# A change to a kernel

A Trainium2 kernel in Tile. Each change is traced through the code before it is run; then its result is given, and at the end why.

## The inputs

From the reference program:

~~~python
D_MODEL = 1024
BATCH = 1
SEQ = 512
DEPTH = 1
D_PLE = 256
EPS = 1e-6
GLA_HEADS = 4
GLA_DK = 64
GLA_DV = 128
GLA_LOWRANK = 16
GLA_TAU = 16.0
GLA_CHUNK = 64
GLA_QK = GLA_HEADS * GLA_DK
GLA_V = GLA_HEADS * GLA_DV
CONV_WIDTH = D_MODEL // 2
CONV_K = 3
D_MIX = GLA_V + CONV_WIDTH
IN_SPLIT_SIZES = (GLA_QK, GLA_QK, GLA_V, GLA_V, GLA_LOWRANK, CONV_WIDTH, CONV_WIDTH, CONV_WIDTH)
D_IN = sum(IN_SPLIT_SIZES)
IN_SPLIT_POINTS = tuple(int(c) for c in np.cumsum(IN_SPLIT_SIZES)[:-1])
N_GROUPS = 4
EXPERTS_PER_GROUP = 4
N_EXPERTS = N_GROUPS * EXPERTS_PER_GROUP
TOP_K = 2
D_EXPERT = D_MODEL // 2
kernel_name = "hymba_gla_shortconv_hiermoe_ple"
_drawn_inputs = setup_inputs
def setup_inputs(seed: int = 0) -> dict:
    key = jax.random.key(seed)
    ks = jax.random.split(key, 24)
    f32 = jnp.float32
    def nrm(k, shape, scale):
        return jax.random.normal(k, shape, f32) * scale
    def gain(k, shape):
        return 1.0 + 0.02 * jax.random.normal(k, shape, f32)
    L = DEPTH
    return {
        "x": nrm(ks[0], (BATCH, SEQ, D_MODEL), 1.0),
        "p": nrm(ks[1], (DEPTH, BATCH, SEQ, D_PLE), 1.0),
        "g_mix": gain(ks[2], (L, D_MODEL)),
        "w_in": nrm(ks[3], (L, D_MODEL, D_IN), D_MODEL ** -0.5),
        "w_gla_gate": nrm(ks[4], (L, GLA_LOWRANK, GLA_QK), GLA_LOWRANK ** -0.5),
        "b_gla_gate": nrm(ks[5], (L, GLA_QK), 0.1),
        "g_gla_out": gain(ks[6], (L, GLA_DV)),
        "w_conv": nrm(ks[7], (L, CONV_K, CONV_WIDTH), CONV_K ** -0.5),
        "w_out": nrm(ks[8], (L, D_MIX, D_MODEL), D_MIX ** -0.5),
        "g_moe": gain(ks[9], (L, D_MODEL)),
        "w_group": nrm(ks[10], (L, D_MODEL, N_GROUPS), D_MODEL ** -0.5),
        "b_group": nrm(ks[11], (L, N_GROUPS), 0.01),
        "w_router": nrm(ks[12], (L, D_MODEL, N_EXPERTS), D_MODEL ** -0.5),
        "b_router": nrm(ks[13], (L, N_EXPERTS), 0.01),
        "w_exp_gate": nrm(ks[14], (L, N_EXPERTS, D_MODEL, D_EXPERT), D_MODEL ** -0.5),
        "w_exp_up": nrm(ks[15], (L, N_EXPERTS, D_MODEL, D_EXPERT), D_MODEL ** -0.5),
        "w_exp_down": nrm(ks[16], (L, N_EXPERTS, D_EXPERT, D_MODEL), D_EXPERT ** -0.5),
        "g_ple": gain(ks[17], (L, D_MODEL)),
        "w_ple_gate": nrm(ks[18], (L, D_MODEL, D_MODEL), D_MODEL ** -0.5),
        "w_ple_proj": nrm(ks[19], (L, D_PLE, D_MODEL), D_PLE ** -0.5),
        "g_final": gain(ks[20], (D_MODEL,)),
    }
def setup_inputs(seed=0):
    import zlib
    import numpy as np
    out = dict(_drawn_inputs(seed))
    spreads = {}
    factors = {'b_gla_gate': 2.73,
     'g_gla_out': 5.081,
     'g_moe': 3.58,
     'b_group': 4.377,
     'b_router': 8.0,
     'g_ple': 8.0,
     'g_final': 2.952}
    for name, (base, spread) in spreads.items():
        noise = np.random.default_rng([zlib.crc32(name.encode()), seed]).standard_normal(out[name].shape)
        drawn = base * np.exp(spread * noise) if base else spread * noise
        out[name] = __import__('jax').numpy.asarray(drawn.astype(out[name].dtype))
    for name, factor in factors.items():
        out[name] = (out[name] * factor).astype(out[name].dtype)
    return out
~~~

## The kernel

This version passes the check below. Parts that the changes do not touch are left out, as marked.

~~~python
from contextlib import ExitStack
import concourse.bass as bass
import concourse.tile as tile
from concourse import mybir
from concourse.masks import make_identity
from concourse._compat import with_exitstack
F32 = mybir.dt.float32
F32R = mybir.dt.float32r
BF16 = mybir.dt.bfloat16
I32 = mybir.dt.int32
U8 = mybir.dt.uint8
AF = mybir.ActivationFunctionType
OP = mybir.AluOpType
AX = mybir.AxisListType
PSUM = bass.MemoryType.PSUM
P = 128
S = 512
D = 1024
NT = S // P
NK = D // P
# ... lines 21 to 25 left out
NE = 16
# ... lines 27 to 29 left out
DPLE = 256
EPS = 1e-6
OUT_OF_RANGE = 4096.0
CAP = 96
# ... lines 34 to 44 left out
class Stream:
    def __init__(self, nc, pool, cap):
        self.nc, self.hl, self.cap, self.rest, self.held = nc, pool, cap, 0, []
        self.free, self.specs, self.loaded, self.ready, self.live = [], [], [], [], 0
# ... lines 49 to 51 left out
    def add(self, src, r0, nk, c0, cn, c1=None, c1n=0, gain=None):
        self.specs.append((src, r0, nk, c0, cn, c1, c1n, gain))
    def slot(self, cols, dt=F32):
        at = self.free.pop(0)
        return at, at[0].tile([P, cols], dt, tag=at[1], name=at[1])
    def give(self, at):
        if len(self.held) < self.rest:
            self.held.append(at)
        else:
            while len(self.held) > self.rest:
                self.free.append(self.held.pop(0))
            self.free.append(at)
        self.load()
    def load(self, n=99, parts=1, eng=None):
        eng = eng or self.nc.sync
        while n and self.free and self.specs:
# ... lines 68 to 72 left out
            src, r0, nk, c0, cn, c1, c1n, gain = spec
            w = cn + c1n
            at, raw = self.slot(nk * w)
            v = raw.rearrange("p (k c) -> p k c", k=nk)
            rows = src[r0:r0 + nk * P, :].rearrange("(k p) c -> p k c", p=P)
            for i in range(parts):
                ks = slice(nk // parts * i, nk // parts * (i + 1))
                eng.dma_start(v[:, ks, :cn], rows[:, ks, c0:c0 + cn])
                if c1n:
                    eng.dma_start(v[:, ks, cn:], rows[:, ks, c1:c1 + c1n])
            self.loaded += [(raw, nk // 2, w, 0, None, gain), (raw, nk // 2, w, 1, at, gain)]
    def split(self, hi=None, lo=None, eng=None, later=False):
        eng = eng or self.nc.vector
        raw, n, w, i, at, gain = self.loaded.pop(0)
# ... lines 87 to 89 left out
        rw = raw[:, n * w * i:n * w * (i + 1)]
        los = []
        if gain is None:
            self.nc.scalar.copy(hi, rw)
            los.append(lambda: eng.tensor_sub(lo, rw, hi.bitcast(F32)))
        else:
            for j in range(n):
                c_, g_ = slice(j * w, (j + 1) * w), gain[:, n * i + j:n * i + j + 1]
                self.nc.scalar.activation(hi[:, c_], rw[:, c_], AF.Copy, scale=g_)
                los.append(lambda c_=c_, g_=g_: eng.scalar_tensor_tensor(
                    lo[:, c_], rw[:, c_], g_, hi[:, c_].bitcast(F32), op0=OP.mult, op1=OP.subtract))
        self.ready.append([(hi[:, j * w:(j + 1) * w], lo[:, j * w:(j + 1) * w]) for j in range(n)])
        def rest():
            for lo_ in los:
                lo_()
            if at is not None:
                self.give(at)
# ... lines 107 to 115 left out
    def take(self):
        if not self.ready:
            assert self.live < self.cap
            self.pump()
        return self.ready.pop(0)
# ... lines 121 to 123 left out
def hymba_layer(ctx, tc, x, p, g_mix, w_in, w_gla_gate, b_gla_gate, g_gla_out, w_conv, w_out,
# ... lines 125 to 128 left out
    p, w_in, w_out = p[0, 0], w_in[0], w_out[0]
    ve, se, pe, ge, sy = nc.vector, nc.scalar, nc.tensor, nc.gpsimd, nc.sync
    ctx.enter_context(tc.manual_schedule())
    def pool(stack, name, bufs, **kw):
        return stack.enter_context(tc.tile_pool(name=name, bufs=bufs, **kw))
    consts = pool(ctx, "consts", 1)
    small = pool(ctx, "small", 4)
    ring = pool(ctx, "ring", 1)
    hlp = pool(ctx, "hlp", 6)
# ... lines 138 to 144 stand in the diff
    def aux_ps(name):
        return psa.tile([P, HALF], F32, tag="aux", name=name)
    def half(i):
        return slice(i * HALF, (i + 1) * HALF)
    def tok(t):
        return slice(t * P, (t + 1) * P)
    W = Stream(nc, hlp, 6)
    def add_columns(src, c0, c1=None, c1n=0, gain=None):
        for i in range(2):
            W.add(src, HALF * i, 4, c0, HALF, c1, c1n, gain if gain is None else gain[:, 4 * i:4 * i + 4])
    xt = [ring.tile([P, 2 * D], F32, tag=f"x{i}", name=f"xs{i}") for i in range(2)]
    def X(t):
        return xt[t // 2][:, (t % 2) * D:(t % 2 + 1) * D]
    ident = consts.tile([P, P], F32, name="ident")
    ones = consts.tile([P, P], F32, name="ones")
    neghalf = consts.tile([P, 1], F32, name="neghalf")
    epst = consts.tile([P, 1], F32, name="epst")
    gmoe = consts.tile([P, D], F32, name="gmoe")
    cst = consts.tile([P, 40], F32, name="cst")
    wr = consts.tile([P, NK, 20], F32, name="wr")
    brt = consts.tile([P, 20], F32, name="brt")
    lg = consts.tile([P, NT, 20], F32, name="lg")
    later = consts.tile([P, 5, 4, 4], U8, name="later")
    ohg = consts.tile([P, NT, NG], F32, name="ohg")
# ... lines 169 to 175 stand in the diff
    def make_routing():
        small_i = dict(allow_small_or_imprecise_dtypes=True)
        ge.iota(iota1, pattern=[[1, CAP]], base=1, channel_multiplier=0, **small_i)
        ge.iota(vals[:, :, :, 0], pattern=[[0, NT], [0, NE]], base=0, channel_multiplier=1, **small_i)
        ge.iota(vals[:, :, :, 1], pattern=[[P, NT], [0, NE]], base=-int(OUT_OF_RANGE), channel_multiplier=0, **small_i)
        ge.memset(onesb, 1.0)
        ge.affine_select(trib, onesb, pattern=[[1, P]], compare_op=OP.is_gt, fill=0.0, base=0, channel_multiplier=-1)
        ge.memset(later, 0.0)
        for j in range(4):
            ge.memset(later[:, :, j, j:], 1.0)
    def norm_rows(v, junk, name):
        s2 = small.tile([P, 2], F32, tag="s2", name="s2" + name)
        se.activation(junk[0], v[:, :HALF], AF.Square, scale=D ** -0.5, accum_out=s2[:, 0:1])
        ve.scalar_tensor_tensor(junk[1], v[:, HALF:], 1.0 / D, v[:, HALF:], op0=OP.mult, op1=OP.mult,
                                accum_out=s2[:, 1:2])
        m = small.tile([P, 1], F32, tag="ms", name="ms" + name)
        ve.scalar_tensor_tensor(m, s2[:, 0:1], EPS, s2[:, 1:2], op0=OP.add, op1=OP.add)
        r = small.tile([P, 1], F32, tag="rstd", name="rs" + name)
        ge.tensor_tensor(r, m, neghalf, op=OP.pow)
        return r
    def bcast(dst, vec, n, eng=ge):
# ... lines 197 to 200 left out
    mc = pool(mx, "mc", 1)
# ... lines 202 to 204 left out
    def t2k(name, dt=F32):
        return t2.tile([P, HALF], dt, tag="t2", name=name)
    def txk(name, dt=F32):
        return tx.tile([P, HALF], dt, tag="tx", name=name)
    hTh = hp.tile([P, NK, S], F32R, name="hTh")
    hTl = hp.tile([P, NK, S], F32R, name="hTl")
    gmix = cst[:, 0:8]
    add_columns(w_in, 512, 1536, 16, gain=gmix)
    for c0 in (0, 2064, 2576, 1024, 1552):
        add_columns(w_in, c0, gain=gmix)
    for ci in range(2):
        add_columns(w_out, HALF * ci)
    def load_x(t):
# ... lines 218 to 224 stand in the diff
        n = vec.shape[-1] // P
        eng.dma_start(rows[r0:r0 + n, :], vec[0].rearrange("(k p) -> k p", p=P))
    load_row(se, 0, g_mix)
    se.preload_act_table_set("natural_log_exp_and_others")
    W.free += [(ring, f"raw{i}") for i in range(3)]
    W.load(1, 2)
    load_x(1)
    W.load(1, 2)
    load_x(2)
    load_x(3)
    for r0, vec in ((8, b_gla_gate), (10, g_gla_out), (23, g_moe), (31, g_ple)):
        load_row(sy, r0, vec)
    sy.dma_start(rows[11:23, :], w_conv[0].rearrange("j (i p) -> (j i) p", p=P))
    sy.dma_start(wg, w_gla_gate[0])
    W.load()
    make_identity(nc, ident)
    ge.memset(neghalf, -0.5)
    ve.memset(ones, 1.0)
    ge.memset(epst, EPS)
    def small_loads():
        ge.dma_start(wr[:, :, 0:4], w_group[0].rearrange("(k p) c -> p k c", p=P))
        ge.dma_start(wr[:, :, 4:20], w_router[0].rearrange("(k p) c -> p k c", p=P))
        bcast(brt[:, 0:4], b_group[0], 4)
        bcast(brt[:, 4:20], b_router[0], 16)
        bcast(gmoe, g_moe[0], D)
    bgla, ggla, wcv = cst[:, 8:10], cst[:, 10:11], cst[:, 11:23]
    def make_cst(a, b_):
        pt = aux_ps(f"pt_rows{a}")
        pe.transpose(pt[:, :b_], rows[:b_, :], ident[:b_, :b_])
        ve.tensor_copy(cst[:, a:b_], pt[:, a:b_])
    def warm(n, pw):
        for _ in range(n):
            pe.matmul(pw[:, :P], ones, ones, start=True, stop=True)
    pw = mm_ps("pw")
    def fold_gain():
        for k in range(NK):
            ge.tensor_scalar(wr[:, k, :], wr[:, k, :], cst[:, 23 + k:24 + k], None, op0=OP.mult)
    xn, rin = {}, {}
    def norm_in(t):
        xn[t] = junk = [txk(f"xn{t}_{i}") for i in range(2)]
        rin[t] = norm_rows(X(t)[:, :], junk, f"mix{t}")
    def scale_in(t):
        junk, r = xn[t], rin[t]
        se.mul(junk[0], X(t)[:, half(0)], r)
        ve.tensor_scalar(junk[1], X(t)[:, half(1)], r, None, op0=OP.mult)
    def tr_in(t):
        for i in range(2):
            pk = aux_ps(f"pk{t}_{i}")
            for k in range(4):
                pe.transpose(pk[:, tok(k)], xn[t][i][:, tok(k)], ident)
            pv = pk.rearrange("p (k t) -> p k t", k=4)
            dh, dl = hTh[:, 4 * i:4 * i + 4, tok(t)], hTl[:, 4 * i:4 * i + 4, tok(t)]
            se.copy(dh, pv)
            ve.tensor_sub(dl, pv, dh.bitcast(F32))
    masks = {b: mc.tile([P, P // 2], U8, name=f"mask{b}") for b in (1, 2, 4, 8, 16, 32, 64)}
    cmask = txk("cmask").rearrange("p (c t) -> p c t", t=P)
    def make_masks():
        mi, mj, mxo, mgt = (txk(f"mi{i}", I32)[:, :P] for i in range(4))
        ge.iota(mi, pattern=[[0, P]], base=0, channel_multiplier=1)
        ge.iota(mj, pattern=[[1, P]], base=0, channel_multiplier=0)
        ve.tensor_tensor(mxo, mi, mj, op=OP.bitwise_xor)
        ve.tensor_tensor(mgt, mj, mi, op=OP.is_gt)
        ve.tensor_tensor(mxo, mxo, mgt, op=OP.mult)
        for b, m_ in masks.items():
            ve.tensor_scalar(m_.rearrange("p (n b) -> p n b", b=b),
                             mxo.rearrange("p (n u b) -> p n u b", u=2, b=b)[:, :, 1, :], float(b), None, op0=OP.is_ge)
        ge.memset(cmask, 1.0)
        ge.memset(cmask[:, :, 0:1], 0.0)
    vt = []
    aT = txk("aT")[:RANK, :]
    at_ = [mc.tile([P, RANK], F32, name=f"at{t}") for t in range(NT)]
    def va_mm(t, pp, ks):
        for k in ks:
            wh, wl = va[k]
            for n, (a, b_) in enumerate(((hTh, wh), (hTh, wl), (hTl, wh))):
                for i in range(2):
                    pe.matmul(pp[i][:, :264], a[:, k, tok(t)], b_[:, i * 264:(i + 1) * 264],
                              start=(k + n == 0), stop=(k == NK - 1 and n == 2))
    def va_out(t, pp):
        v_ = t2k(f"v{t}")
        ve.tensor_copy(at_[t], pp[1][:, 248:264])
        se.copy(v_[:, :264], pp[0][:, :264])
        ve.tensor_copy(v_[:, 264:], pp[1][:, :248])
# ... lines 308 to 310 left out
    pp = {}
# ... lines 312 to 353 left out
    def proj_steps(names, done):
        ws, dst = [], []
        def step(k):
# ... lines 357 to 360 left out
            wh, wl = ws[k]
# ... lines 362 to 383 left out
        se.activation(ab, pz, AF.Abs, bias=bgla[:, pr:pr + 1])
# ... lines 385 to 387 left out
        se.activation(ab, ab, AF.Exp, scale=-1.0)
        se.activation(ab, ab, AF.Ln, bias=ones[:, 0:1])
# ... lines 390 to 441 left out
    def scores(b, cc):
        R = qz[lv.index(b) % 2]
        pl = aux_ps(f"pl{b}_{cc}").rearrange("p (c h t) -> p c h t", c=2, t=64)
# ... lines 445 to 456 left out
        ge.tensor_tensor(qk[pr], qT[pr], kT[pr], op=OP.mult)
    def diag(cc):
        pd = aux_ps(f"pdg{cc}")
# ... lines 460 to 467 left out
        se.activation(e, cum[pr], AF.Exp, scale=1.0 / TAU)
# ... lines 469 to 472 left out
        se.activation(kdv, kdv, AF.Exp, scale=1.0 / TAU)
        kE.append(kdv)
    def state_mul(pr):
        e = qE[pr]
        El.append(mc.tile([P, NT], F32, name=f"el{pr}"))
# ... lines 478 to 488 left out
    to, po_ = [], {}
# ... lines 490 to 505 left out
    def state(c):
        pd = aux_ps(f"pd{c}")
# ... lines 508 to 523 left out
        se.activation(osq[c], pm, AF.Ln, scale=1.0 / DV, bias=epst)
        se.activation(osq[c], osq[c], AF.Exp, scale=-0.5)
    def o_out(c):
        ve.scalar_tensor_tensor(to[c], to[c], ggla, osq[c], op0=OP.mult, op1=OP.mult)
    gla = [lambda: (diag_mul(0), diag_mul(1), lev_sub(1)), lambda: (lev_sub(2), lev_exp(1)),
           lambda: (diag(0), lev_sub(4), lev_exp(2), lev_mul(1)), lambda: diag(1)]
    for j, b in enumerate(lv):
        def first(j=j, b=b):
# ... lines 532 to 552 left out
    def u_out(i, pj):
        cus.append(mw.tile([P, S + 2], F32, tag="cu", name=f"cu{i}", bufs=4))
        ge.memset(cus[i][:, 0:2], 0.0)
        ve.tensor_mul(cus[i][:, 2:], pj, cT[i])
    def conv(i):
        cu, w_ = cus[i], [wcv[:, j * 4 + i:j * 4 + i + 1] for j in range(3)]
        ve.tensor_scalar(cT[i], cu[:, 2:], w_[2], None, op0=OP.mult)
        ve.scalar_tensor_tensor(cT[i], cu[:, 1:S + 1], w_[1], cT[i], op0=OP.mult, op1=OP.add)
        ve.scalar_tensor_tensor(cT[i], cu[:, 0:S], w_[0], cT[i], op0=OP.mult, op1=OP.add)
    y01, yc23 = {}, {}
    def y_tiles():
        y01["c"] = ring.tile([P, 2 * D], F32R, tag="raw3", name="yc01")
        y01["g"] = ring.tile([P, 2 * D], F32R, tag="raw4", name="yg01")
        for n in "hl":
            yc23[n] = [t2k(f"yc23{n}{i}", F32R) for i in range(2)]
    def conv_dst(i, n):
        return (y01["c"][:, (n == "l") * D + 256 * i:(n == "l") * D + 256 * (i + 1)],
                yc23[n][i // 2][:, 256 * (i % 2):256 * (i % 2 + 1)])
    def b_lo(i):
        for j in range(2):
            hi, lo = conv_dst(i, "h")[j], conv_dst(i, "l")[j]
            ve.tensor_sub(lo, cT[i][:, 256 * j:256 * (j + 1)], hi.bitcast(F32))
            for t in range(2):
                yTh[4 + i, 2 * j + t], yTl[4 + i, 2 * j + t] = hi[:, tok(t)], lo[:, tok(t)]
# ... lines 577 to 584 left out
    sgs = []
    def g_out(i, pj):
        sgs.append(t2k(f"sg{i}"))
        se.activation(sgs[i], pj, AF.Silu)
    def gla_out(t):
        for i in range(4):
            tv = to[t][:, tok(2 * (i % 2) + i // 2)]
            ge.tensor_tensor(tv, tv, sgs[i][:, tok(t)], op=OP.mult)
    def gla_split(t):
        if t < 2:
            yh, yl = (y01["g"][:, (2 * t + n) * HALF:(2 * t + n + 1) * HALF] for n in range(2))
        else:
            yh, yl = (t2k(f"yg{t}{n}", F32R) for n in "hl")
        se.copy(yh, to[t])
        ve.tensor_sub(yl, to[t], yh.bitcast(F32))
        for i in range(4):
            j = 2 * (i % 2) + i // 2
            yTh[i, t], yTl[i, t] = yh[:, tok(j)], yl[:, tok(j)]
# ... lines 603 to 605 left out
    W.add(w_ple_proj[0], 0, 2, 0, D)
    add_columns(w_exp_gate[0, 0], 0)
    for e in range(NE):
# ... lines 609 to 611 left out
        if e + 1 < NE:
            add_columns(w_exp_gate[0, e + 1], 0)
        for ci in range(2):
            W.add(w_exp_down[0, e], 0, 4, HALF * ci, HALF)
    sy.dma_start(xd[S:], x[:P])
# ... lines 617 to 624 left out
    pin, pTt, pT, wp, prj_, prjs = [], [], [], [], {}, []
    hilo = []
    def keep(tiles, dt):
        tiles.append(W.slot(2 * D, dt))
    def read_p():
        at, pi = W.slot(NT * DPLE)
        pi = pi.rearrange("p (t c) -> p t c", t=NT)
        sy.dma_start(pi, p.rearrange("(t p) c -> p t c", p=P))
        pin.extend((at, pi))
    def p_tr(k):
        pv = pTt[0][1].rearrange("p (k t) -> p k t", k=4)
        pt = aux_ps(f"ppt{k}")
        for t in range(NT):
            pe.transpose(pt[:, tok(t)], pin[1][:, t, tok(k)], ident)
        hh, hl = pv[:, k], pv[:, 2 + k]
        se.copy(hh, pt)
        ve.tensor_sub(hl, pt, hh.bitcast(F32))
        pT.append((hh, hl))
# ... lines 643 to 659 stand in the diff
        t, ci = divmod(i, 2)
        prj_[t, ci] = prjs[t // 2][1][:, half(2 * (t % 2) + ci)]
        se.copy(prj_[t, ci], pps_[i])
    prj.close()
    ringb = pool(ctx, "ringb", 1, side="right", reuse_waits="tile")
    for i in range(2):
        for t in range(NT):
            sy.dma_start(X(t)[:, half(i)], x[tok(t), half(i)])
# ... lines 668 to 670 left out
    def out_proj(t, ci, at=()):
        at = dict(at)
        pp = mm_ps(f"wo{t}_{ci}")
        for k in range(NK):
            if k in at:
                at[k]()
            if t == 0 and k % 2 == 0:
                wo.extend(W.take())
            wh, wl = wo[8 * ci + k]
            for n, (a, b_) in enumerate(((yTh, wh), (yTh, wl), (yTl, wh))):
# ... lines 681 to 687 stand in the diff
            pe.transpose(pt[:, tok(k)], X(t)[:, i * HALF + k * P:i * HALF + (k + 1) * P], ident)
# ... lines 689 to 709 stand in the diff
            plog[t] = mm_ps(f"plog{t}")
        pl = plog[t]
# ... lines 712 to 718 stand in the diff
        gt = rtp.tile([P, 5, 4, 4], F32, tag="gt", name=f"gt{t}")
        geq = rtp.tile([P, 5, 4, 4], F32, tag="geq", name=f"geq{t}")
        ve.tensor_tensor(gt, one, two, op=OP.is_gt)
        ve.tensor_tensor(geq, one, two, op=OP.is_ge)
        ve.copy_predicated(gt, later, geq)
        won = rtp.tile([P, 5, 4], F32, tag="won", name=f"won{t}")
        ve.tensor_reduce(won, gt, axis=AX.X, op=OP.add)
        og = ohg[:, t, :]
        ve.tensor_scalar(og, won[:, 0, :], 3.5, None, op0=OP.is_gt)
        ogb = og[:, :, None].to_broadcast([P, NG, EPG])
        ve.scalar_tensor_tensor(Aa[:, t], won[:, 1:5, :], 2.5, ogb, op0=OP.is_gt, op1=OP.mult)
        ve.scalar_tensor_tensor(Af[:, t], won[:, 1:5, :], 3.5, ogb, op0=OP.is_gt, op1=OP.mult)
    def rank(t):
        pr_ = mm_ps(f"prank{t}")
        av = Aa.rearrange("p t g e -> p t (g e)")
        for u in range(t + 1):
            pe.matmul(pr_[:, :NE], trib if u == t else onesb, av[:, u], start=(u == 0), stop=(u == t))
        ve.scalar_tensor_tensor(key[:, t], pr_[:, :NE], 1.0, av[:, t], op0=OP.add, op1=OP.mult)
        for e in range(2):
            ve.tensor_scalar(oh01[e][:, t, :], iota1, key[:, t, e:e + 1], None, op0=OP.is_equal)
# ... lines 739 to 748 stand in the diff
        if c0 == 0:
            sv = small.tile([CAP, 1], F32, tag="sv", name="sv" + name)
            ve.tensor_reduce(sv, pi[:CAP, 0:2], axis=AX.X, op=OP.add)
            if fill:
                ve.tensor_scalar(toki[:, e:e + 1], sv, OUT_OF_RANGE, S - 1.0, op0=OP.add, op1=OP.min)
# ... lines 754 to 761 stand in the diff
        cmax = rtp.tile([P, 1], F32, name="cmax", bufs=1)
        ve.tensor_reduce(cmax, pcnt[:, :NE], axis=AX.X, op=OP.max)
        ve.tensor_copy(cmaxi, cmax)
    wt = []
    sec = rtp.tile([P, NT, NE], BF16, name="sec", bufs=1)
    def weights():
        gl, el = lg[:, :, 0:4], lg[:, :, 4:20]
        gm = rtp.tile([P, NT], F32, name="gm", bufs=1)
        ve.tensor_reduce(gm, gl, axis=AX.X, op=OP.max)
        d_ = rtp.tile([P, NT, 4], F32, name="d_", bufs=1)
        ve.tensor_tensor(d_, gl, gm[:, :, None].to_broadcast([P, NT, 4]), op=OP.subtract)
        se.activation(d_, d_, AF.Exp)
        m = [rtp.tile([P, NT], F32, name=f"m{i}", bufs=1) for i in range(2)]
        wt.extend((d_, m))
        wt.append(rtp.tile([P, 5, 4, 4], F32, tag="gt", name="c_").rearrange("p a b c -> p (a b c)")[:, :NT * NE].rearrange("p (t e) -> p t e", t=NT))
        s_ = rtp.tile([P, 5, 4, 4], F32, tag="geq", name="s_").rearrange("p a b c -> p (a b c)")[:, :NT * NE].rearrange("p (t e) -> p t e", t=NT)
        wt.append(s_)
        for m_, a_ in zip(m, (Af.rearrange("p t g e -> p t (g e)"), sec)):
            ve.tensor_tensor(s_, el, a_, op=OP.mult)
# ... lines 781 to 786 stand in the diff
        ve.tensor_reduce(z_, d_, axis=AX.X, op=OP.add)
        ve.scalar_tensor_tensor(z_, m[1], 1.0, z_, op0=OP.add, op1=OP.mult)
        ve.reciprocal(cw[0], z_)
        ve.tensor_mul(cw[1], cw[0], m[1])
        for d2, a_, c2 in ((c_, Af.rearrange("p t g e -> p t (g e)"), cw[0]), (s_, sec, cw[1])):
            ve.tensor_tensor(d2, a_, c2[:, :, None].to_broadcast([P, NT, NE]), op=OP.mult)
        ve.tensor_tensor(c_, c_, s_, op=OP.add)
        for j in range(2, 5):
            ve.tensor_copy(vals[:, :, :, j], c_)
            if j < 4:
                ve.tensor_tensor(c_, c_, vals[:, :, :, j], op=OP.subtract)
    pps = [mm_ps(f"wo{t}_0") for t in range(NT)]
    for k in range(NK):
        if k % 2 == 0:
            wo.extend(W.take())
        wh, wl = wo[k]
        for t in range(NT):
            for n, (a, b_) in enumerate(((yTh, wh), (yTh, wl), (yTl, wh))):
                pe.matmul(pps[t], a[k, t], b_, start=(k + n == 0), stop=(k == NK - 1 and n == 2))
        if k % 2:
            W.done()
            W.pump()
    for t in range(NT):
# ... lines 810 to 820 stand in the diff
        if t == NT - 1:
            at[7] = lambda: logits(t, range(4))
        out_proj(t, 1, at)
        if t == 3:
            for u in range(2):
                sy.dma_start(xd[tok(u)], X(u))
        if t == 1:
            W.give((ring, "raw3"))
            W.give((ring, "raw4"))
        W.pump()
# ... lines 831 to 856 stand in the diff
    fullest()
    lo2 = W.split(later=True)
    lo1()
    mx.close()
    mo = pool(ctx, "mo", 1, reuse_waits="tile")
    rt = pool(ctx, "rt", 1, reuse_waits="tile")
    moe = ctx.enter_context(ExitStack())
    ohp = pool(moe, "ohp", 2, reuse_waits="tile")
    w2 = pool(moe, "w2", 3, reuse_waits="tile")
    xe = [mo.tile([P, D], F32, name=f"xe{i}") for i in range(2)]
    ye = [mo.tile([P, D], F32, name=f"ye{i}") for i in range(2)]
    def w2k(name, dt=F32):
        return w2.tile([P, HALF], dt, tag="w2", name=name)
    def one_hot(e, key, name, eng=ve):
        oh = ohp.tile([P, NT, CAP], BF16, tag="oh", name="oh" + name)
        for t in range(NT):
# ... lines 873 to 879 stand in the diff
        return t_[:, e:e + 1]
    def split_T(pt, name, n):
        hh, hl = (w2.tile([P, HALF if n > CAP else 4 * CAP], F32R, tag="xT", name=name + c_, bufs=10) for c_ in "hl")
        se.copy(hh[:, :4 * n], pt[:, :4 * n])
        ve.tensor_sub(hl[:, :4 * n], pt[:, :4 * n], hh[:, :4 * n].bitcast(F32))
        return [(hh[:, k * n:(k + 1) * n], hl[:, k * n:(k + 1) * n]) for k in range(4)]
    def transposed(src, name, n=CAP):
        pt = aux_ps("pt_" + name)
# ... lines 888 to 908 stand in the diff
            k = k0 + i
            xh, xl = xT[k]
            for n, (a, b_) in enumerate(((xh, wh), (xh, wl), (xl, wh))):
                pe.matmul(dst, a, b_, start=(k + n == 0), stop=(k == nk - 1 and n == 2))
    def stream_mm(dst, xT, nk, then=(), ahead=True):
        then = dict(then)
        for h in range(nk // 2):
            mm3(dst, xT, W.take(), 2 * h, nk)
            W.done()
            if h in then:
                then[h]()
            if ahead:
                W.pump()
    def scatter(y_, idx):
        ge.indirect_dma_start(out=xd, out_offset=bass.IndirectOffsetOnAxis(ap=idx, axis=0), in_=y_, in_offset=None,
                              bounds_check=S + P - 1, oob_is_err=True, compute_op=OP.add)
    done = {0, 1}
# ... lines 926 to 932 stand in the diff
    def slots_oh(e):
        if e < NE and e not in oh:
            oh[e] = one_hot(e, key, f"{e}")
# ... lines 936 to 947 stand in the diff
        many = nc.values_load(cmaxi[0:1, 0:1], min_val=0, max_val=S)
        with tc.If(many > CAP, preferred_fallthrough_block=False):
# ... lines 950 to 956 stand in the diff
                    for k in range(xT.shape[-1] // CAP):
                        wk = wks[k % len(wks)]
                        sy.dma_start(wk, rows_[k * P:(k + 1) * P, c0:c0 + HALF])
                        pe.matmul(dst, xT[:, k * CAP:(k + 1) * CAP], wk, start=(k == 0),
                                  stop=(k == xT.shape[-1] // CAP - 1))
                def turned(dst, src):
                    pt = aux_ps("pt_v")
                    for k in range(4):
                        pe.transpose(pt[:, k * CAP:(k + 1) * CAP], src[:, tok(k)], ident[:CAP, :CAP])
# ... lines 966 to 977 stand in the diff
                        turned(xv[:, 4 * CAP * i:4 * CAP * (i + 1)], xr[:CAP, half(i)])
# ... lines 979 to 991 stand in the diff
    ohl = []
    def last_one_hot():
        ohl.append(w2.tile([P, 4 * CAP], F32, tag="xT", name="ohl", bufs=10))
        for t in range(NT):
            ve.tensor_scalar(ohl[0][:, t * CAP:(t + 1) * CAP], iota1, key[:, t, NE - 1:NE], None, op0=OP.is_equal)
    def last_one_hot_tr():
        pt = aux_ps("pt_ohl")
        for t in range(NT):
            pe.transpose(pt[:CAP, tok(t)], ohl[0][:, t * CAP:(t + 1) * CAP], ident)
        se.copy(ohT, pt[:CAP])
        a0, a1 = Af[:, :, NG - 1, EPG - 1], sec[:, :, NE - 1]
        c0 = rt.tile([P, NT], F32, name="cwl0")
        ve.tensor_mul(c0, cw[0], a0)
        ve.tensor_mul(cwl, cw[1], a1)
        ve.tensor_add(cwl, cwl, c0)
    def last_y(pd, ci):
        yh, yl = (yslot[0][1][:CAP, (2 * ci + i) * HALF:(2 * ci + i + 1) * HALF] for i in range(2))
        se.copy(yh, pd[:CAP])
        ylast.append((yh, yl))
        return lambda: ve.tensor_sub(yl, pd[:CAP], yh.bitcast(F32))
    def last_add(t, ci):
        pz = aux_ps(f"pz{t}_{ci}")
        for n, y_ in enumerate(ylast[ci]):
            pe.matmul(pz, ohT[:, tok(t)], y_, start=(n == 0), stop=(n == 1))
        x_ = X(t)[:, half(ci)]
        ve.scalar_tensor_tensor(x_, pz, cwl[:, t:t + 1], x_, op0=OP.mult, op1=OP.add)
    def read_x(t):
        if t % 2 == 0:
            xt[t // 2] = W.slot(2 * D)[1]
        sy.dma_start(X(t), xd[tok(t)])
    yslot = []
    ylast = []
    pgs[0] = mm_ps("pg0")
# ... lines 1025 to 1031 stand in the diff
        W.rest, W.cap = REST[e], CAPS[e]
        pus[e] = mm_ps(f"pu{e}")
        if e == 0:
            then = {0: lambda: (slots_mm(2), rows_of(2), slots_oh(3)), 1: lambda: x_tr(1, 0), 2: lambda: x_tr(1, 1),
                    3: lambda: (times_up(0), slots_mm(3), rows_of(3), slots_oh(4))}
        else:
            then = {3: lambda: (times_up(e), slots_oh(e + 4))}
        stream_mm(pus[e][:CAP], xTs[e], NK, then)
        pgs[e + 1] = mm_ps(f"pg{e + 1}")
        then = {1: lambda: h_tr(e), 3: lambda: silu(e + 1)}
        if e == NE - 2:
            then[3] = lambda: (silu(e + 1), se.preload_act_table_set("sigmoid_and_others"))
        stream_mm(pgs[e + 1][:CAP], xTs[e + 1], NK, then)
        for ci in range(2):
            pd = mm_ps(f"pd{e}_{ci}")
# ... lines 1047 to 1056 stand in the diff
    W.rest = 0
    W.cap = 6
    W.free += W.held
    W.held = []
    add_columns(w_ple_gate[0], 0, gain=cst[:, 31:39])
    W.specs[1:1] = [lambda: keep(yslot, F32R), lambda: read_x(0), lambda: read_x(1)]
    add_columns(w_ple_gate[0], HALF, gain=cst[:, 31:39])
    W.specs += [lambda: keep(hilo, F32R), lambda: keep(hilo, F32R), lambda: read_x(2), lambda: read_x(3)]
    W.specs.append(lambda: bcast(gmoe, g_final, D, sy))
    W.load()
    W.pump(2)
    pus[e] = mm_ps(f"pu{e}")
    stream_mm(pus[e][:CAP], xTs[e], NK, {3: lambda: times_up(e)}, ahead=False)
# ... lines 1070 to 1073 left out
    pds = [mm_ps(f"pd{e}_{ci}") for ci in range(2)]
    for ci in range(2):
        for h in range(2):
            mm3(pds[ci][:CAP], hTs[e], W.take(), 2 * h, 4)
# ... lines 1078 to 1083 left out
    def x2_tr(t, ci, later=False):
        pt = aux_ps(f"px2_{t}_{ci}")
        for k in range(4):
            pe.transpose(pt[:, tok(k)], X(t)[:, ci * HALF + k * P:ci * HALF + (k + 1) * P], ident)
        hh, hl = f2k(f"x2h{t}_{ci}", F32R), f2k(f"x2l{t}_{ci}", F32R)
        se.copy(hh, pt)
        x2T.setdefault(t, []).extend((hh[:, tok(k)], hl[:, tok(k)]) for k in range(4))
# ... lines 1091 to 1093 left out
    def norm_gate(t):
        junk = [(xe + ye)[t][:, half(i)] for i in range(2)]
        rp[t] = norm_rows(X(t)[:, :], junk, f"ple{t}")
    def gate(t, ci, at=()):
        at = dict(at)
        pg = mm_ps(f"pgate{t}_{ci}")
        for k in range(NK):
            if k in at:
                at[k]()
            mm3(pg, [None] * k + x2T[t][k:], wq[ci][k:k + 1], k, NK)
        sg = f2k(f"gate{t}_{ci}")
        se.activation(sg, pg, AF.Sigmoid, scale=rp[t])
        ve.tensor_mul(sg, sg, prj_[t, ci])
        x_ = X(t)[:, half(ci)]
        ve.tensor_add(x_, x_, sg)
    def final(t):
        j_ = (xe + ye)[t]
        r = norm_rows(X(t)[:, :], [j_[:, half(i)] for i in range(2)], f"fin{t}")
        for i in range(2):
            ve.scalar_tensor_tensor(j_[:, half(i)], X(t)[:, half(i)], r, gmoe[:, half(i)], op0=OP.mult, op1=OP.mult)
            sy.dma_start(out[tok(t), half(i)], j_[:, half(i)])
    wlo = [W.split(later=True)]
    ylo = last_y(pds[0], 0)
    wlo.append(W.split(later=True))
# ... lines 1118 to 1126 left out
    for h in range(2):
        wq[0] += W.take()
    def second():
        lo = x2_tr(0, 1, later=True)
        wlo = [W.split(later=True) for _ in range(2)]
# ... lines 1132 to 1134 left out
        for h in range(2):
            wq[0].extend(W.take())
# ... lines 1137 to 1148 left out
    for t in range(NT):
        n = t + 1
        at = [{}, {}]
# ... lines 1152 to 1165 left out
    xg, j_ = (xe + ye)[t - 1], (xe + ye)[t]
# ... lines 1167 to 1189 left out
    r = small.tile([P, 1], F32, tag="rstd", name="rs_last")
    ge.tensor_tensor(r, m, neghalf, op=OP.pow)
# ... lines 1192 to 1200 left out
def kernel(**inputs):
# ... lines 1202 to 1206 left out
    for name in _INS:
        a = _np.ascontiguousarray(inputs[name])
        arrays[f"in_{name}_dram"] = a
        args.append(nc.dram_tensor(f"in_{name}_dram", a.shape, mybir.dt.from_np(a.dtype), kind="ExternalInput").ap())
    for i, (shape, dtype) in enumerate(_OUTS):
        dt = mybir.dt.from_np(_np.dtype(dtype))
        args.append(nc.dram_tensor(f"out_{i}_dram", shape, dt, kind="ExternalOutput").ap())
# ... lines 1214 to 1217 left out
~~~

## The check

Each version is built for the chip and then run in the instruction-level simulator with its race detector on. The run must end, and the outputs must be finite and agree with the reference within bounds. A version can fail by a data race, a semaphore race, a deadlock, NaN or inf, wrong values, a read of memory that it has not written, or a refusal by the build. The simulator fills memory that was never written with NaN and refuses most reads of bytes that still belong to an earlier tile. Tile gives a tile its slot at its first write; tiles of one tag take their slots in the order in which the code first writes them, while other ready work may be reordered; a deadlock over slots is found when the kernel is built. The race detector takes semaphore waits and drains, with what follows from them, as order. Queue order serves between TensorE's matmuls and transposes, except in the row-tile case below; on another engine it does not order a compute instruction's write after an earlier compute instruction's read, whatever the distance. It also counts as data races, when nothing orders them, two engines on one PSUM bank and 32-partition quadrant, reads included; two matmuls from different row tiles of one tiling mode into one bank and quadrant; and two Pool instructions in which different Q7 cores both read or both write the same 16 partitions, the cores being counted from each operand's start partition. A wait on an engine's compute instruction covers its earlier compute instructions. Most reads of SBUF or PSUM bytes last written under another tensor's name are refused, padding included.

## Change 1, to the kernel above

~~~diff
--- before.py
+++ after.py
@@ -138,7 +138,7 @@
     ps = pool(ctx, "ps", 4, space=PSUM)
     psa = pool(ctx, "psa", 4, space=PSUM)
     dram = pool(ctx, "dram", 1, space=bass.MemoryType.DRAM)
-    h2d = dram.tile([S, D], F32, name="h2d")
+    xgd = dram.tile([S, D], F32, name="xgd")
     xd = dram.tile([S + P, D], F32, name="xd")
     def mm_ps(name):
         return ps.tile([P, HALF], F32, tag="mm", name=name)
@@ -169,7 +169,7 @@
     Aa, Af = (consts.tile([P, NT, NG, EPG], BF16, name=f"A{i}") for i in range(2))
     key = consts.tile([P, NT, NE], F32, name="key")
     iota1 = consts.tile([P, CAP], BF16, name="iota1")
-    vals = consts.tile([P, NT, NE, 5], BF16, name="vals")
+    vals = consts.tile([P, NT, NE, 8], BF16, name="vals")
     onesb = consts.tile([P, P], BF16, name="onesb")
     trib = consts.tile([P, P], BF16, name="trib")
     rtp = pool(ctx, "rtp", 2)
@@ -218,7 +218,7 @@
         for i in range(2):
             sy.dma_start(X(t)[:, half(i)], x[tok(t), half(i)])
     load_x(0)
-    rows = mc.tile([P, P], F32, name="rows")
+    rows = t2k("rows")[:, :P]
     wg = mc.tile([RANK, 256], F32, name="wg")
     ve.memset(rows, 0.0)
     def load_row(eng, r0, vec):
@@ -643,17 +643,19 @@
         if k == 1:
             W.give(pin[0])
     pps_ = {}
-    def ple(i):
+    def ple(j):
+        i, k = divmod(j, 2)
         t, ci = divmod(i, 2)
-        if i == 0:
-            for _ in range(2):
-                wp.extend(W.take())
-        pps_[i] = pp = mm_ps(f"pp{t}_{ci}")
-        for k in range(2):
-            (xh, xl), (wh, wl) = pT[k], wp[k]
-            for n, (a, b_) in enumerate(((xh, wh), (xh, wl), (xl, wh))):
-                pe.matmul(pp, a[:, tok(t)], b_[:, half(ci)], start=(k + n == 0), stop=(k == 1 and n == 2))
-        if i == 7:
+        if j < 2:
+            wp.extend(W.take())
+        if k == 0:
+            pps_[i] = mm_ps(f"pp{t}_{ci}")
+        (xh, xl), (wh, wl) = pT[k], wp[k]
+        for n, (a, b_) in enumerate(((xh, wh), (xh, wl), (xl, wh))):
+            pe.matmul(pps_[i], a[:, tok(t)], b_[:, half(ci)], start=(k + n == 0), stop=(k == 1 and n == 2))
+        if k:
+            ple_out(i)
+        if j == 15:
             W.done(2)
             W.give(pTt[0][0])
     def ple_out(i):
@@ -681,7 +683,9 @@
                 pe.matmul(pp, a[k, t], b_, start=(k + n == 0), stop=(k == NK - 1 and n == 2))
         xv = X(t)[:, half(ci)]
         ve.tensor_add(xv, xv, pp)
-    x1T, h2, s2m, rs_moe = {}, {}, {}, {}
+    x1T, xg, s2m = {}, {}, {}
+    junk = [t2k(f"junk{i}") for i in range(2)]
+    rsm = rtp.tile([P, NT], F32, name="rsm", bufs=1)
     def x1_tr(t, i):
         pt = mm_ps(f"px_{t}_{i}")
         for k in range(4):
@@ -689,21 +693,21 @@
         x1T[t, i] = mw.tile([P, HALF], F32, tag="cu", name=f"x1T{t}{i}", bufs=4)
         se.copy(x1T[t, i], pt)
     def square0(t):
-        h2[t] = h2[0] if t == 3 else [t2k(f"h2_{t}_{i}") for i in range(2)]
         s2m[t] = small.tile([P, 2], F32, tag="s2", name=f"s2moe{t}")
-        se.activation(h2[t][0], X(t)[:, half(0)], AF.Square, scale=D ** -0.5, accum_out=s2m[t][:, 0:1])
+        se.activation(junk[0], X(t)[:, half(0)], AF.Square, scale=D ** -0.5, accum_out=s2m[t][:, 0:1])
     def square1(t):
         v = X(t)[:, half(1)]
-        ve.scalar_tensor_tensor(h2[t][1], v, 1.0 / D, v, op0=OP.mult, op1=OP.mult, accum_out=s2m[t][:, 1:2])
+        ve.scalar_tensor_tensor(junk[1], v, 1.0 / D, v, op0=OP.mult, op1=OP.mult, accum_out=s2m[t][:, 1:2])
         m = small.tile([P, 1], F32, tag="ms", name=f"msmoe{t}")
         ve.scalar_tensor_tensor(m, s2m[t][:, 0:1], EPS, s2m[t][:, 1:2], op0=OP.add, op1=OP.add)
-        rs_moe[t] = small.tile([P, 1], F32, tag="rstd", name=f"rsmoe{t}")
-        ge.tensor_tensor(rs_moe[t], m, neghalf, op=OP.pow)
-    def norm_moe(t):
-        for i in range(2):
-            ve.scalar_tensor_tensor(h2[t][i], X(t)[:, half(i)], rs_moe[t], gmoe[:, half(i)],
-                                    op0=OP.mult, op1=OP.mult)
-            sy.dma_start(h2d[tok(t), half(i)], h2[t][i])
+        ge.tensor_tensor(rsm[:, t:t + 1], m, neghalf, op=OP.pow)
+    def gained(t, i):
+        if t < 2:
+            xg[t, i] = t2k(f"xg{t}_{i}")
+        else:
+            xg[t, i] = xg[t - 2, i]
+        ve.tensor_mul(xg[t, i], X(t)[:, half(i)], gmoe[:, half(i)])
+        sy.dma_start(xgd[tok(t), half(i)], xg[t, i])
     plog = {}
     def logits(t, ks=range(NK)):
         if 0 in ks:
@@ -712,7 +716,7 @@
         for k in ks:
             pe.matmul(pl[:, :20], x1T[t, k // 4][:, tok(k % 4)], wr[:, k, :], start=(k == 0), stop=(k == NK - 1))
         if NK - 1 in ks:
-            ve.scalar_tensor_tensor(lg[:, t, :], pl[:, :20], rs_moe[t], brt, op0=OP.mult, op1=OP.add)
+            ve.scalar_tensor_tensor(lg[:, t, :], pl[:, :20], rsm[:, t:t + 1], brt, op0=OP.mult, op1=OP.add)
     def route(t):
         lv_ = lg[:, t, :].rearrange("p (s j) -> p s j", j=4)
         one, two = lv_[:, :, :, None].to_broadcast([P, 5, 4, 4]), lv_[:, :, None, :].to_broadcast([P, 5, 4, 4])
@@ -739,10 +743,10 @@
     oh01 = [rtp.tile([P, NT, CAP], BF16, name=f"oh{i}", bufs=1) for i in range(2)]
     toki = rtp.tile([CAP, NE], I32, name="toki", bufs=1)
     rowi = rtp.tile([CAP, NE], I32, name="rowi", bufs=1)
-    sw = rtp.tile([CAP, NE], F32, name="sw", bufs=1)
+    sw = rtp.tile([CAP, NE, 2], F32, name="sw", bufs=1)
     pslot = rtp.tile([P, 1], F32, name="pslot", bufs=1)
     ge.iota(pslot, pattern=[[0, 1]], base=S, channel_multiplier=1, allow_small_or_imprecise_dtypes=True)
-    def slots(e, oh, vals, toki, rowi, sw, name, c0=0, c1=5, fill=False):
+    def slots(e, oh, vals, toki, rowi, sw, name, c0=0, c1=8, fill=False):
         pi = aux_ps(f"pslot{name}_{c0}")
         for t in range(NT):
             pe.matmul(pi[:CAP, c0:c1], oh[:, t, :], vals[:, t, e, c0:c1], start=(t == 0), stop=(t == NT - 1))
@@ -754,8 +758,8 @@
             else:
                 ve.tensor_scalar(toki[:, e:e + 1], sv, OUT_OF_RANGE, None, op0=OP.add)
             ve.tensor_scalar(rowi[:, e:e + 1], sv, OUT_OF_RANGE, pslot[:CAP], op0=OP.add, op1=OP.min)
-        if c1 == 5:
-            ve.tensor_reduce(sw[:, e:e + 1], pi[:CAP, 2:5], axis=AX.X, op=OP.add)
+        if c1 == 8:
+            ve.tensor_reduce(sw[:, e], pi[:CAP, 2:8].rearrange("p (w j) -> p w j", j=3), axis=AX.X, op=OP.add)
     cmaxi = rtp.tile([P, 1], I32, name="cmaxi", bufs=1)
     cw = [rtp.tile([P, NT], F32, name=f"cw{i}", bufs=1) for i in range(2)]
     def fullest():
@@ -781,6 +785,13 @@
             ve.tensor_reduce(m_, s_, axis=AX.X, op=OP.add)
         ve.tensor_sub(m[1], m[1], m[0])
         se.activation(m[1], m[1], AF.Exp)
+    def norms():
+        r3 = rtp.tile([P, NT, 3], BF16, name="r3", bufs=1)
+        for j in range(3):
+            ve.tensor_copy(r3[:, :, j], rsm)
+            if j < 2:
+                ve.tensor_tensor(rsm, rsm, r3[:, :, j], op=OP.subtract)
+        ve.tensor_copy(vals[:, :, :, 5:8], r3[:, :, None, :].to_broadcast([P, NT, NE, 3]))
     def weights2():
         d_, m, c_, s_ = wt
         z_ = rtp.tile([P, NT], F32, name="z_", bufs=1)
@@ -810,11 +821,11 @@
         xv = X(t)[:, half(0)]
         ve.tensor_add(xv, xv, pps[t])
     for t in range(NT):
-        at = {1: lambda: (square0(t), x1_tr(t, 0))}
+        at = {1: lambda: (square0(t), x1_tr(t, 0), gained(t, 0))}
         if t:
             at[2] = lambda: (square1(t - 1), x1_tr(t - 1, 1))
             at[3] = lambda: logits(t - 1)
-            at[4] = lambda: (route(t - 1), norm_moe(t - 1))
+            at[4] = lambda: (route(t - 1), gained(t - 1, 1))
             at[6] = lambda: rank(t - 1)
         if t in (1, 2):
             at[5] = lambda: p_tr(t - 1)
@@ -831,26 +842,26 @@
     t = NT - 1
     W.done(4)
     lo0 = W.split(later=True)
+    ple(0)
     x1_tr(t, 1)
     square1(t)
-    lo0()
-    ple(0)
-    norm_moe(t)
+    gained(t, 1)
     for u in range(2, NT):
         sy.dma_start(xd[tok(u)], X(u))
+    lo0()
+    ple(1)
+    ple(2)
     logits(t, range(4, NK))
     lo1 = W.split(later=True)
-    ple(1)
-    ple_out(0)
-    ple(2)
+    for j in range(3, 6):
+        ple(j)
     route(t)
-    ple_out(1)
     rank(t)
+    ple(6)
+    for e in range(2):
+        slots(e, oh01[e], vals, toki, rowi, sw, f"{e}", 0, 2, fill=True)
     ve.tensor_tensor(sec, Aa.rearrange("p t g e -> p t (g e)"), Af.rearrange("p t g e -> p t (g e)"),
                      op=OP.subtract)
-    ple_out(2)
-    for e in range(2):
-        slots(e, oh01[e], vals, toki, rowi, sw, f"{e}", 0, 2, fill=True)
     pcnt = mm_ps("pcnt")
     for t in range(NT):
         pe.matmul(pcnt[:, :NE], onesb, Aa.rearrange("p t g e -> p t (g e)")[:, t], start=(t == 0), stop=(t == NT - 1))
@@ -873,7 +884,7 @@
             eng.tensor_scalar(oh[:, t, :], iota1, key[:, t, e:e + 1], None, op0=OP.is_equal)
         return oh
     def gather(x_, idx):
-        ge.indirect_dma_start(out=x_, out_offset=None, in_=h2d,
+        ge.indirect_dma_start(out=x_, out_offset=None, in_=xgd,
                               in_offset=bass.IndirectOffsetOnAxis(ap=idx, axis=0),
                               bounds_check=S - 1, oob_is_err=False)
     def col(t_, e):
@@ -888,21 +899,21 @@
         for k in range(4):
             pe.transpose(pt[:, k * n:(k + 1) * n], src[:n, tok(k)], ident[:n, :n])
         return split_T(pt, name, n)
-    for e in range(2):
-        gather(xe[e][:CAP], col(toki, e))
-    W.free += [(ring, f"x{i}") for i in range(2)]
+    x0 = ring.tile([P, 2 * D], F32, tag="x0", name="xe_0")
+    gather(x0[:CAP, :D], col(toki, 0))
+    gather(xe[1][:CAP], col(toki, 1))
+    W.free.append((ring, "x1"))
     W.load()
-    for i in range(3, 6):
-        ple(i)
+    for j in range(7, 11):
+        ple(j)
     weights()
-    for i in range(3, 6):
-        ple_out(i)
     se.preload_act_table_set("silu_and_others")
     lo2()
-    xT = transposed(xe[0][:, half(0)], "xT0a") + transposed(xe[0][:, half(1)], "xT0b")
-    for i in range(6, 8):
-        ple(i)
-        ple_out(i)
+    norms()
+    for j in range(11, 16):
+        ple(j)
+    xT = transposed(x0[:, half(0)], "xT0a") + transposed(x0[:, half(1)], "xT0b")
+    W.give((ring, "x0"))
     weights2()
     def mm3(dst, xT, ws, k0, nk):
         for i, (wh, wl) in enumerate(ws):
@@ -926,7 +937,7 @@
     xTs, hTs, sgs, pgs, pus = {0: xT}, {}, {}, {}, {}
     def silu(e):
         sgs[e] = w2k(f"sg{e}")
-        se.activation(sgs[e][:CAP], pgs[e][:CAP], AF.Silu)
+        se.activation(sgs[e][:CAP], pgs[e][:CAP], AF.Silu, scale=sw[:, e, 1:2])
     def x_tr(e, i):
         if e < NE:
             xTs.setdefault(e, []).extend(transposed(xe[e % 2][:, half(i)], f"xT{e}_{i}"))
@@ -936,12 +947,12 @@
     def slots_mm(e):
         if e < NE and e not in done:
             done.add(e)
-            slots(e, oh[e], vals, toki, rowi, sw, f"{e}")
+            slots(e, oh[e], vals, toki, rowi, sw, f"{e}", fill=(e < 4))
     def rows_of(e):
         if e < NE:
             gather(xe[e % 2][:CAP], col(toki, e))
     def times_up(e):
-        ve.tensor_mul(sgs[e][:CAP], sgs[e][:CAP], pus[e][:CAP])
+        ve.scalar_tensor_tensor(sgs[e][:CAP], pus[e][:CAP], sw[:, e, 1:2], sgs[e][:CAP], op0=OP.mult, op1=OP.mult)
     def h_tr(e):
         hTs[e] = transposed(sgs[e], f"hT{e}")
     def overflow(free_x):
@@ -950,7 +961,7 @@
             with tc.For_i(0, NE, 1) as ei:
                 ke = rt.tile([P, NT], F32, name="ke")
                 ve.tensor_copy(ke, key[:, :, bass.ds(ei, 1)].rearrange("p t o -> p (t o)"))
-                va_ = rt.tile([P, NT, 5], BF16, name="va_")
+                va_ = rt.tile([P, NT, 8], BF16, name="va_")
                 ve.tensor_copy(va_, vals[:, :, bass.ds(ei, 1), :].rearrange("p t o c -> p t (o c)"))
                 def product(dst, xT, w, c0, wks):
                     rows_ = w[0, bass.ds(ei, 1)].rearrange("o r c -> (o r) c")
@@ -966,12 +977,11 @@
                     ve.tensor_copy(dst, pt[:, :4 * CAP])
                 xr, xv, hv, yv = xe[free_x], ye[0][:, :8 * CAP], ye[0][:, :4 * CAP], ye[1][:CAP]
                 sv, wa, wb = xr[:CAP, :HALF], xr[:, HALF:], ye[0][:, HALF:]
-                for rep in range(1, -(-S // CAP)):
-                    kb = rt.tile([P, NT], F32, name="kb")
-                    ve.tensor_scalar(kb, ke, float(-CAP * rep), None, op0=OP.add)
+                with tc.For_i(1, -(-S // CAP), 1):
+                    ve.tensor_scalar(ke, ke, float(-CAP), None, op0=OP.add)
                     tk, rw = rt.tile([CAP, 1], I32, name="tk"), rt.tile([CAP, 1], I32, name="rw")
-                    wv = rt.tile([CAP, 1], F32, name="wv")
-                    slots(0, one_hot(0, kb[:, :, None], f"v{rep}"), va_[:, :, None, :], tk, rw, wv, f"v{rep}")
+                    wv = rt.tile([CAP, 1, 2], F32, name="wv")
+                    slots(0, one_hot(0, ke[:, :, None], "v"), va_[:, :, None, :], tk, rw, wv, "v")
                     ge.memset(xr, 0.0)
                     gather(xr[:CAP], tk)
                     for i in range(2):
@@ -979,13 +989,13 @@
                     pgv, puv = mm_ps("pgv"), mm_ps("puv")
                     product(pgv[:CAP], xv, w_exp_gate, 0, [wa])
                     product(puv[:CAP], xv, w_exp_up, 0, [wa])
-                    se.activation(sv, pgv[:CAP], AF.Silu)
-                    ve.tensor_mul(sv, sv, puv[:CAP])
+                    se.activation(sv, pgv[:CAP], AF.Silu, scale=wv[:, 0, 1:2])
+                    ve.scalar_tensor_tensor(sv, puv[:CAP], wv[:, 0, 1:2], sv, op0=OP.mult, op1=OP.mult)
                     turned(hv, sv)
                     for ci in range(2):
                         pdv = mm_ps("pdv")
                         product(pdv[:CAP], hv, w_exp_down, HALF * ci, [wa, wb])
-                        ve.tensor_scalar(yv[:, half(ci)], pdv[:CAP], wv, None, op0=OP.mult)
+                        ve.tensor_scalar(yv[:, half(ci)], pdv[:CAP], wv[:, 0, 0:1], None, op0=OP.mult)
                     scatter(yv, rw)
     ohT = rt.tile([CAP, S], F32R, name="ohT")
     cwl = rt.tile([P, NT], F32, name="cwl")
@@ -1025,7 +1035,7 @@
     W.pump(1)
     stream_mm(pgs[0][:CAP], xTs[0], NK, {3: lambda: silu(0)})
     for e in range(2):
-        slots(e, oh01[e], vals, toki, rowi, sw, f"{e}", 2, 5)
+        slots(e, oh01[e], vals, toki, rowi, sw, f"{e}", 2, 8)
     overflow(0)
     oh = {2: one_hot(2, key, "2", ve)}
     for e in range(NE - 1):
@@ -1047,10 +1057,10 @@
             y_ = ye[e % 2][:CAP, half(ci)]
             if ci == 0:
                 first = last_one_hot if e == NE - 4 else lambda: slots_mm(e + 4)
-                then = {0: first, 1: lambda: se.activation(y_, pd[:CAP], AF.Copy, scale=sw[:, e:e + 1])}
+                then = {0: first, 1: lambda: se.activation(y_, pd[:CAP], AF.Copy, scale=sw[:, e, 0:1])}
             else:
                 then = {0: lambda: (x_tr(e + 2, 0), last_one_hot_tr() if e == NE - 4 else None),
-                        1: lambda: (se.activation(y_, pd[:CAP], AF.Copy, scale=sw[:, e:e + 1]), x_tr(e + 2, 1), rows_of(e + 4))}
+                        1: lambda: (se.activation(y_, pd[:CAP], AF.Copy, scale=sw[:, e, 0:1]), x_tr(e + 2, 1), rows_of(e + 4))}
             stream_mm(pd[:CAP], hTs[e], 4, then, ahead=(e < NE - 2 or ci == 0))
         scatter(ye[e % 2][:CAP], col(rowi, e))
     e = NE - 1
~~~

### Trace

1. Hunks in order.
 - `h2d` becomes `xgd`, same shape.
 - `vals` grows from 5 to 8 columns (384 bytes a partition).
 - `rows` moves from `mc` to a `t2` slot.
 - `ple` is cut into 16 half steps on the `mm` banks.
 - `h2` becomes two `junk` tiles and four `xg` tiles in `t2`. `rs_moe` becomes `rsm[:, t:t + 1]`.
 - `logits` reads `rsm`.
 - `sw` becomes `[CAP, NE, 2]`, and `slots` ends at column 8.
 - `norms` is new.
 - The calls in the output projection and its tail are reordered.
 - `gather` reads `xgd`. Expert 0's rows go to ring tile `x0`.
 - `silu` and `times_up` use the norm from `sw`, the overflow block uses the norm from `wv`, and `slots_mm` passes `fill=(e < 4)`.
 - The overflow repetition becomes a `For_i`.
 - The deferred `slots` call covers 2 to 8, and the scales become `sw[:, e, 0:1]`.

2. Algebra of the moved norm. `gained` stores `X * gmoe`, so the gate and up products lack the factor r. `silu` applies it as `scale=sw[:, e, 1:2]`, and `times_up` computes `pus * r * sgs`. The result is silu(r·g)·r·u, the same function as before. Router logits still use raw `x1T`, `wr` and `rsm`, before `norms` changes `rsm`.

3. Columns of `vals`. Iota writes columns 0 and 1, `weights2` writes 2, 3 and 4, and `norms` writes 5:8 with three bf16 parts of r. `pi[:CAP, 2:8].rearrange("p (w j) -> p w j", j=3)` gives `[96, 2, 3]`, and the reduce over X gives `[96, 2]`, which is the shape of `sw[:, e]`. Index 0 is the routing weight and index 1 is r. An empty slot gets 0 in both, so its row contributes 0 where the gathered data is finite.

4. `t2` slots. Before, `h2` needed six tiles. Now `junk[0]` and `xg0_0` come at t=0, then `xg1_0`, `junk[1]` and `xg0_1` at t=1, and `xg1_1` at t=2, k=4: again six, but the fifth is wanted at t=1, k=4 instead of t=2, k=1. Is a slot missing there? The yg2 tiles are last read at t=2, k=3, so no `yg2` slot is released between those two points. The bufs count of `t2` is left out. The sixth is wanted just after that last read and waits only on earlier matmuls, so no cycle shows. `rows` is zeroed over its 128 columns before its DMAs. Its last `make_cst` call is in left-out lines.

5. `xg[2, i]` reuses `xg[0, i]` after a DMA that reads it. It is the same tile, so the write-after-read is tracked.

6. `ple`. `ple(0)` opens `pps_[0]` and `ple(1)` closes it, with `px_3_1` between them on another `mm` bank. The live tiles are at most `wo3_1`, `plog3`, `pp0` and `px_3_1`, which is four of four. `start=True` clears bits only in its own bank and quadrants (the Trainium skill, "PSUM — Partial Sum Buffer"), so the interleaved group keeps its sum. Later `pp3` stays open across `pcnt`, and that is two banks.

7. Does `ple(0)` read a low part that `lo0()` has not written? The cap is 6 halves. The second output-projection column set holds 4, so the pumps leave the two `w_ple_proj` halves ready. After `W.done(4)`, `lo0` belongs to the next half, of `w_exp_gate`. The body of `pump` is left out, but the counts agree with this.

8. First write of `xe[0]`. Expert 0 now uses `x0`, and expert 2 is the first gather into `xe[0]`. `fill=(e < 4)` clamps its empty slots to row 511, so all 96 rows are written. `xe[1]` is filled through expert 1. `x0[:CAP, :D]` is filled by `slots(0, ..., 0, 2, fill=True)`, and its slot is given back after both transposes.

9. The new reads of `sw`. `silu(e)` now has `scale=sw[:, e, 1:2]`. The only write of `sw` is in `slots`, under `if c1 == 8:`. For experts 0 and 1 the early call is `slots(e, oh01[e], vals, toki, rowi, sw, f"{e}", 0, 2, fill=True)`: c1 is 2, so it writes `toki` and `rowi` and leaves `sw` alone.

10. Where is the first call that writes `sw[:, 0]`? The printed order is `stream_mm(pgs[0][:CAP], xTs[0], NK, {3: lambda: silu(0)})`, and only then `for e in range(2): slots(e, oh01[e], ..., 2, 8)`. Inside `stream_mm`, NK = 8 gives h = 0, 1, 2, 3. At h = 3, `then[3]()` traces `silu(0)`, an ACTIVATE on `pgs[0][:CAP]` whose scale operand is `sw[:, 0, 1:2]` on 96 partitions. Nothing has written any byte of `sw` yet.

11. Could another line write `sw` earlier? After `sw = rtp.tile([CAP, NE, 2], ...)` there is no memset. `slots_mm` runs only for e ≥ 2 and inside the later expert loop, and `done = {0, 1}` excludes 0 and 1. `weights`, `norms` and `weights2` write `vals`, `rsm` and `cw`, not `sw`. Tile takes dependencies from traced order, so the later `slots` write becomes a write after this read and cannot move ahead of it. In the old code `silu(0)` had no scale and `sw` was first read at `pd`, after the deferred call, so the old order was sound.

12. What follows from the read. `sw` has a slot of its own in `rtp` (`bufs=1`) and no earlier tile of that name. The operand is memory never written: NaN fill in the simulator, on every schedule. That NaN would spread through `sgs[0]`, but the read itself comes first.

13. Remaining places. `silu(1)` comes after the deferred call, so `sw[:, 1]` is written by then, and `times_up(0)` likewise. In the overflow loop `slots(0, ..., wv, "v")` uses c1 = 8 and writes `wv` before `se.activation(sv, ..., scale=wv[:, 0, 1:2])`. `ke` is decremented by 96 before each use and copied fresh for each expert, which matches the old `kb`.

14. Weighing. The slot pressure of step 4 is at most possible and rests on left-out counts. The read in `silu(0)` is certain, because the first writer of `sw[:, 0, 1:2]` is traced after it. The forecast is a failure by a read of memory never written, with NaN as its consequence if the read itself is let through.

Verdict before the run: it reads memory that it has not written, or goes out of bounds (chance of passing: 3 in 100).

### Result

The version read memory that it had not written, or went out of bounds.

~~~text
RuntimeError: Attempt to read data for sbuf tensor sw_1740 (id: 213) accessed memory that's uninitialized
~~~

## Trying a fix

Steps 9 to 12 found this fault: `sw` in the message (sbuf tensor `sw_1740`, id 213) is the scale operand of `silu(0)`, traced ahead of the deferred `slots` calls. `silu(0)` must follow them; the `slots` calls themselves can stay in place, before `overflow(0)`.

~~~diff
--- before.py
+++ after.py
@@ -1034,7 +1034,8 @@
     pgs[0] = mm_ps("pg0")
     W.pump(1)
-    stream_mm(pgs[0][:CAP], xTs[0], NK, {3: lambda: silu(0)})
+    stream_mm(pgs[0][:CAP], xTs[0], NK)
     for e in range(2):
         slots(e, oh01[e], vals, toki, rowi, sw, f"{e}", 2, 8)
+    silu(0)
     overflow(0)
     oh = {2: one_hot(2, key, "2", ve)}
~~~

Both deferred calls now write `sw[:, 0]` and `sw[:, 1]` on 96 partitions before any scale reads them, and `weights2` and `norms` precede them. No tile is added; `pgs[0]` keeps its bank slightly longer, while `pus[0]` opens later. The last pump's copies move ahead of `silu(0)` on ScalarE, with no visible cycle. The nested `For_i` and the first write of `xe[0]` inside the `If` could still hide a fault, but a pass is likelier. Chance of passing: 77 in 100.

The patched version passed the check.

The pass confirms that the order of `silu(0)` and the deferred `slots` calls was the fault; the patched version was not run on a chip. The patch cures it: both columns of `sw` for expert 0 are written before the scale reads them. It gives up `silu(0)` inside its stream, before the last `W.pump()`. The forecast's words on that pump's copies guess at the left-out body of `pump`. The printed code shows no other such place.

## Why change 1 failed

The deciding rule comes from the check and the message: most reads of memory not yet written are refused, and this one, of `sw`, was. The message names the tensor but no instruction; the printed order makes `silu(0)` the first reader.

Before the change `silu(0)` had no scale, and the first read of `sw` was the Copy of `pd`, after the deferred call.

The result on a chip would be wrong too: ScalarE computes `func(scale * in + bias)`, so expert 0's gate would be scaled by stale SBUF contents (not run).

The trace in hindsight. Steps 9 to 11 decided it. Step 4, "instead of t=2, k=1": the old fifth tile, `h2_1_1`, is first written at t=2, k=2; the tile at k=1 is the fourth. Step 8, "expert 2 is the first gather into `xe[0]`": in code order `gather(xr[:CAP], tk)` in `overflow(0)` comes earlier, with `xr` being `xe[0]`; the claim holds only where that branch is skipped. Steps 4 and 7 rested on left-out lines, the `t2` count and the body of `pump`. The patched version keeps both arrangements, so in the check those doubts close without a deadlock or an unwritten read. The trace named no second certain fault.

To carry over. When a factor moves from stored data into an operand of a later instruction, find the first instruction in code order that now reads it. Check that the write of the bytes it reads is traced before it, in a prologue as well as in the loop.
